# A change to a kernel

A Trainium2 kernel in Tile. Each change is traced through the code before it is run; then its result is given, and at the end why.

## The inputs

From the reference program:

~~~python
D_MODEL = 1024
BATCH = 1
SEQ = 512
DEPTH = 1
HEAD_DIM_A = 64
WIDTH_A = D_MODEL // 2
N_HEADS_A = WIDTH_A // HEAD_DIM_A
HEAD_DIM_B = 64
WIDTH_B = D_MODEL // 2
N_HEADS_B = WIDTH_B // HEAD_DIM_B
CONV_K = 5
CHUNK = 64
N_DIR = 2
N_GROUPS = 4
EXPERTS_PER_GROUP = 8
N_EXPERTS = N_GROUPS * EXPERTS_PER_GROUP
TOP_K = 2
D_EXPERT = D_MODEL // 4
N_MOD = 6
EPS = 1e-6
NEG_INF = -1e30
SPLIT_WIDTHS = (3 * WIDTH_A, WIDTH_A, 2 * N_DIR * N_HEADS_A,
                2 * WIDTH_B, WIDTH_B, WIDTH_B, 2 * N_DIR * N_HEADS_B, 2 * D_MODEL)
D_IN = sum(SPLIT_WIDTHS)
SPLIT_POINTS = tuple(sum(SPLIT_WIDTHS[: i + 1]) for i in range(len(SPLIT_WIDTHS) - 1))
DEPTH_2 = 2
MLA_HEADS = 4
QK_NOPE_DIM = 128
QK_ROPE_DIM = 64
QK_HEAD_DIM = QK_NOPE_DIM + QK_ROPE_DIM
V_HEAD_DIM = 128
Q_LORA_RANK = 256
KV_LORA_RANK = 128
ROPE_THETA = 10000.0
SB_HEADS = 4
SB_HEAD_DIM = 128
D_FF = 2816
CONV_WIDTH = 3
BLOCK_Q = 128
SUB = 16
N_SUB = BLOCK_Q // SUB
MLA_WIDTH = MLA_HEADS * V_HEAD_DIM
def setup_inputs(seed=0):
    out = dict(first_inputs(seed))
    for name, value in second_inputs(seed + 1).items():
        if name != "x":
            out[name + "_2"] = value
    return out
def setup_inputs(seed=0):
    import zlib
    import numpy as np
    out = dict(_drawn_inputs(seed))
    spreads = {}
    factors = {'ada_b': 5.421,
     'norm_mix_g': 8.0,
     'norm_ffn_g': 5.012,
     'gdn_norm_g': 8.0,
     'mlstm_i_bias': 31.403,
     'mlstm_f_bias': 2.734,
     'mlstm_norm_g': 8.0,
     'final_norm_g': 2.78,
     'g_norm1_2': 8.0,
     'b_in_2': 7.641,
     'g_q_lat_2': 8.0,
     'g_kv_lat_2': 8.0,
     'g_q_head_2': 8.0,
     'g_k_head_2': 8.0,
     'g_norm2_2': 6.512,
     'b_conv_2': 7.055}
    for name, (base, spread) in spreads.items():
        noise = np.random.default_rng([zlib.crc32(name.encode()), seed]).standard_normal(out[name].shape)
        drawn = base * np.exp(spread * noise) if base else spread * noise
        out[name] = __import__('jax').numpy.asarray(drawn.astype(out[name].dtype))
    for name, factor in factors.items():
        out[name] = (out[name] * factor).astype(out[name].dtype)
    return out
~~~

## The kernel

This version passes the check below. Parts that the changes do not touch are left out, as marked.

~~~python
import contextlib
import numpy as np
import concourse.bacc as bacc
import concourse.bass as bass
import concourse.tile as tile
from concourse import mybir
from concourse.bass_utils import run_bass_kernel_spmd
F32 = mybir.dt.float32
F32R = mybir.dt.float32r
I32 = mybir.dt.int32
U32 = mybir.dt.uint32
AF = mybir.ActivationFunctionType
OP = mybir.AluOpType
# ... lines 14 to 16 left out
P = 128
T = 512
# ... lines 19 to 21 left out
NEG = -1.0e30
NMAIN, NEXT = 16, 16
# ... lines 24 to 32 left out
    same = (p[:, None] // 64) == (p[None, :] // 64)
# ... lines 34 to 144 left out
class Build:
    def __init__(self, tc, I, O, order=None):
        self.tc, self.nc, self.I, self.O = tc, tc.nc, I, O
# ... lines 148 to 156 left out
    def act(self, out, in_, func, **kw):
        s = _SET.get(func)
        if s is not None and s != self.curset:
            self.nc.scalar.preload_act_table_set(s)
            self.curset = s
        return self.nc.scalar.activation(out, in_, func, **kw)
    def mm(self, out, lhsT, rhs, start=True, stop=True):
        return self.nc.tensor.matmul(out, lhsT, rhs, start=start, stop=stop)
    def tr(self, out, in_, ident):
        return self.nc.tensor.transpose(out, in_, ident)
    def tt(self, out, a, b, op, eng=None):
        return (eng or self.nc.vector).tensor_tensor(out, a, b, op=op)
# ... lines 169 to 173 left out
    def stt(self, out, a, s, b, op0, op1, eng=None):
        return (eng or self.nc.vector).scalar_tensor_tensor(out, a, s, b, op0=op0, op1=op1)
    def dma(self, q, out, in_):
        return getattr(self.nc, q).dma_start(out, in_)
# ... lines 178 to 199 left out
    def setup(self, ctx):
        tc, nc = self.tc, self.nc
        self.gp = ctx.enter_context(tc.tile_pool(name="gp", bufs=1))
        self.ps = ctx.enter_context(tc.tile_pool(name="ps", bufs=1, space=PSUM))
        self.dp = ctx.enter_context(tc.tile_pool(name="dp", bufs=1, space=DRAM))
# ... lines 205 to 225 left out
    def pd(self, name="pd"):
        return self.ps.tile([P, T], F32, tag="d", bufs=self.ps_d, name=name)
    def pc(self, name="pc"):
        return self.ps.tile([P, T], F32, tag="c", bufs=self.ps_c, name=name)
    def segment(self, name, ctx):
        self.wp = ctx.enter_context(self.tc.tile_pool(name="wp_" + name, bufs=1, reuse_waits="tile"))
# ... lines 232 to 235 left out
        t = self.wp.tile([P, nk, n], F32, tag="raw", bufs=self.raw_bufs, name="raw")
# ... lines 237 to 239 left out
    def _sel(self, t, key, sel):
        if sel[0] == "c":
            _, k0, nk, c0, n = sel
            return t[:, k0:k0 + nk, c0:c0 + n], [P, nk, n], None
        if sel[0] == "h":
            _, k0, nk, h0, nh, per, off, w = sel
            v = t[:, k0:k0 + nk, :].rearrange("p k (h e) -> p k h e", e=per)[:, :, h0:h0 + nh, off:off + w]
            return v, [P, nk, nh * w], (nh, w)
        _, c0, n = sel
        v = t[:, :, c0:c0 + n].unsqueeze(2).to_broadcast([P, t.shape[1], 2, n])
        return v, [P, t.shape[1], 2 * n], (2, n)
    def _split(self, idx):
        key, sel = self.order_in[idx] if self.order_in is not None else self.order[idx]
        raw = self.raws[key]
# ... lines 254 to 256 left out
        hi = self.wp.tile([P, 1024], F32R, tag="whi", bufs=self.w_bufs, name="whi")
        lo = self.wp.tile([P, 1024], F32R, tag="wlo", bufs=self.w_bufs, name="wlo")
        n = shape[1] * shape[2]
        hv = hi[:, :n].rearrange("p (k n) -> p k n", k=shape[1])
# ... lines 261 to 266 left out
        eng = self.nc.gpsimd if self.lo_pool[idx % len(self.lo_pool)] else self.nc.vector
        self.tt(lw, src, ho.bitcast(F32), OP.subtract, eng=eng)
# ... lines 269 to 287 left out
        for j, (k, _) in enumerate(self.order_in):
# ... lines 289 to 328 left out
    def fm_g(self, u, j, nk, act, k0=0, ps=None, first=True, last=True, step=2):
        _, hv, lv = u
# ... lines 331 to 337 left out
        ps = self.lead_ps.pop((key, sel), None)
# ... lines 339 to 352 left out
        for _ in self.lead_g(units, act):
# ... lines 354 to 357 left out
        ps = [self.pd() for _ in us]
        nk = us[0][1].shape[1]
        def mm(i, k):
            self.mm3(ps[i], us[i][1][:, k, :], us[i][2][:, k, :], act[0][:, k, :], act[1][:, k, :], k == 0, k == nk - 1)
# ... lines 362 to 376 left out
    def ada(self, w, c, bias, out, groups, eng=None):
# ... lines 378 to 431 left out
    def rsqrt(self, v):
        sh = list(v.shape)
        y, t = [self.gp.tile(sh, F32, tag=f"nr{i}_{sh[1:]}", name=self.nm("nr"), bufs=2) for i in range(2)]
        self.act(t, v, AF.Ln)
        self.act(y, t, AF.Exp, scale=-0.5)
# ... lines 437 to 445 left out
    def stats_sq(self, x, pool=None):
        sq = pool.tile([P, T], F32, tag="sq0", bufs=4, name="sq") if pool else self.gp.tile([P, T], F32, tag="sq", bufs=2, name="sq")
        self.act(sq, x, AF.Square)
        return sq
    def stats_mm(self, ps, k, sq, w=None, n=KD - 1):
# ... lines 451 to 453 left out
        part = self.gp.tile([P, T], F32, tag="sq", bufs=2, name="part")
        self.nc.vector.tensor_copy(part, ps)
        return part
    def stats_cols(self, p2, o, part, sq, w=None):
# ... lines 458 to 467 left out
    def norm_stats(self, xs, pool):
        ps = self.pc("pn")
        for k in range(KD):
            sq = self.stats_sq(xs[k], pool)
# ... lines 472 to 474 left out
    def residual(self, x, ps, g, m, st):
# ... lines 476 to 478 left out
        sq = self.gp.tile([P, T], F32, tag="sq", bufs=2, name="sq")
# ... lines 480 to 485 left out
        ps = self.pc(name)
# ... lines 487 to 501 left out
    def proj_norm(self, *args):
        with self.tc.tile_pool(name="pn", bufs=1, reuse_waits="tile") as pool:
            yield from self.proj_norm_in(pool, *args)
    def proj_norm_in(self, pool, units, act, x, gt, A, B, nxt):
# ... lines 506 to 508 left out
        hi, lo = self.h
# ... lines 510 to 518 left out
        pd = [self.pd() for _ in us]
        def mm(ps, u, a, c, ks):
            for k in ks:
                self.mm3(ps[:, c], u[1][:, k, :], u[2][:, k, :], a[0][:, k, c], a[1][:, k, c], k == 0, k == nk - 1)
        def resid(i, c):
            m = m0 + i
            self.stt(x[:, m, c], pd[i][:, c], gt[:, m:m + 1], x[:, m, c], OP.mult, OP.add)
            sq = pool.tile([P, T // 2], F32, tag="sqh", bufs=5, name="sq")
# ... lines 527 to 582 left out
        pv = [self.pd() for _ in vs]
# ... lines 584 to 606 left out
    def drive(self, main, fill):
        credit = 0.0
        for want in main:
            credit += want or 0.0
            while fill is not None and credit > 0.0:
                try:
                    credit -= next(fill) or 0.0
                except StopIteration:
                    fill = None
# ... lines 616 to 634 left out
    def chain(*gens):
        for g in gens:
            yield from g
    @staticmethod
    def drain(g):
        if g is not None:
            for _ in g:
                pass
    def tok_major(self, w, n0, evac, dim=KD):
        key = (w, 0, KD, n0, 256)
        hi, lo = self.h
        us = [self.unit(key, ("c", kh * 4, 4, 0, 256)) for kh in range(2)]
        for t in range(4):
# ... lines 648 to 651 left out
            for kk in range(KD):
                _, hv, lv = us[kk // 4]
# ... lines 654 to 666 left out
        self.act(out, ps, AF.Copy, scale=self.vc(wname, 2 * nt + j))
# ... lines 668 to 671 left out
    def softplus(self, x, out, mx, tag):
        nc = self.nc
        sh = list(x.shape)
        e, u, l, c = [mx.tile(sh, F32, tag=f"{tag}{i}", name=self.nm(tag)) for i in range(4)]
        self.act(c, x, AF.Abs)
        self.act(e, c, AF.Exp, scale=-1.0)
# ... lines 678 to 689 left out
    def gates(self, mx, gp, tp):
        nc = self.nc
        ps = self.fm(*self.gate_unit, self.h)
# ... lines 693 to 732 left out
        sh = [P, 2, 4, 8]
# ... lines 734 to 751 left out
        for hh in range(2):
            self.mm(pcd[64 * hh:64 * hh + 64, 0:64], self.ones[:, 0:64], gmv[:, :, :, hh])
        self.cds = mx.tile([P, 8, 2, 4], F32, name="cds")
        pv = pcd[:, 0:64].rearrange("p (a d n f) -> p a d n f", a=2, d=2, n=4)
# ... lines 756 to 779 left out
    def gdn_pre(self, qk, v, decay=None):
# ... lines 781 to 788 left out
        sq = [self.stats_sq(qk[:, j, :]) for j in range(2)]
        for j in range(4):
# ... lines 791 to 798 left out
            if j == 2:
                self.drain(decay)
            yield 3.0
    def gdn_decay(self, g, mx):
        nc = self.nc
        hs = slice(4 * g, 4 * g + 4)
# ... lines 805 to 819 left out
    def gdn(self, g, mx, qk, v, Y, Tm, z_d, o_d, side=None, decay=None):
        nc = self.nc
        hs = slice(4 * g, 4 * g + 4)
# ... lines 823 to 844 left out
        for which in range(2):
            pss = [self.pc("pG") for _ in range(2)]
# ... lines 847 to 856 left out
            for d in range(2):
                for hh in range(2):
                    pv = pss[hh].rearrange("p (f x) -> p f x", f=2)
# ... lines 860 to 933 left out
        py = self.pc("pY")
# ... lines 935 to 951 left out
        for d in range(2):
            pss = [self.pc("pw") for _ in range(2)]
            for f in range(2):
                for n2 in range(4):
                    for a in range(2):
                        for hh in range(2):
                            par = hh ^ a
                            r = slice(64 * par, 64 * par + 64)
                            c = (f * 4 + n2) * 64
                            self.mm(pss[par][64 * hh:64 * hh + 64, c:c + 64], Rk[r, d, n2, 2 * f + hh, :], Y[r, d, 2 * f + hh, n2, :])
            for par in range(2):
                dst = wT[:, d].rearrange("p f (n a i) -> p f n a i", n=4, a=2)[:, :, :, par, :]
                src = pss[par].rearrange("p (f n i) -> p f n i", f=2, n=4)
# ... lines 965 to 970 left out
        for s2 in range(4):
            ps = self.pc("pu")
            for x in range(2):
                s = 2 * s2 + x
                for h in range(4):
                    for d in range(2):
                        n = s if d == 0 else 7 - s
                        r = slice(64 * (n % 2), 64 * (n % 2) + 64)
# ... lines 979 to 992 left out
        for s in range(8):
            if s:
                pss = [self.pc("pv") for _ in range(2)]
                for f in range(2):
                    for a in range(2):
                        for d in range(2):
                            hh = d ^ a
                            n = s if d == 0 else 7 - s
                            r = slice(64 * (n % 2), 64 * (n % 2) + 64)
                            k = slice(64 * hh, 64 * hh + 64)
                            self.mm(pss[hh][r, f * 64:f * 64 + 64], wT[k, d, f, 64 * n:64 * n + 64], S[k, s, d, f, :])
                for hh in range(2):
                    v = vn[:, s, hh::2, :]
                    self.tt(v, v, pss[hh][:, 0:128].rearrange("p (f e) -> p f e", f=2), OP.add)
                yield 0.5 + self.step(side)
            if s < 7:
                pss = [self.pc("pS") for _ in range(2)]
                for f in range(2):
                    for a in range(2):
                        for d in range(2):
                            hh = d ^ a
                            h = 2 * f + hh
                            n = s if d == 0 else 7 - s
                            r = slice(64 * (n % 2), 64 * (n % 2) + 64)
                            k = slice(64 * hh, 64 * hh + 64)
                            self.mm(pss[d][k, f * 64:f * 64 + 64], kd[r, d, n // 2, h, :], vn[r, s, h, :])
# ... lines 1019 to 1021 left out
                for d in range(2):
                    p2 = pss[d][:, 0:128].rearrange("p (f e) -> p f e", f=2)
# ... lines 1024 to 1027 left out
                if s == 0:
                    self.act(zf, zf, AF.Silu)
                    self.tt(zf, zf, self.rc("gdn_g").unsqueeze(1).to_broadcast([P, 16, 64]), OP.mult, eng=nc.gpsimd)
                yield 0.5 + self.step(side)
        self.drain(side)
        o = mx.tile([P, 4, 4, 64], F32, tag="kt", name="o")
        for d in range(2):
            pss = [self.pc("pe") for _ in range(2)]
            for n2 in range(4):
                for f in range(2):
                    for a in range(2):
                        for hh in range(2):
                            par = hh ^ a
                            n = 2 * n2 + par
                            s = n if d == 0 else 7 - n
                            k = slice(64 * hh, 64 * hh + 64)
                            c = (n2 * 2 + f) * 64
                            self.mm(pss[hh][64 * par:64 * par + 64, c:c + 64], qT[k, f, 64 * n:64 * n + 64], S[k, s, d, f, :])
            for hh in range(2):
                ec = self.egc[:, d, :, 4 * g + hh:4 * g + 4:2].unsqueeze(3).to_broadcast([P, 4, 2, 64])
                pev = pss[hh].rearrange("p (n f e) -> p n f e", n=4, f=2)
                ov = o[:, :, hh::2, :]
                if d == 0:
                    self.tt(ov, pev, ec, OP.mult)
                else:
# ... lines 1053 to 1055 left out
                    self.tt(ov, ov, tv, OP.add, eng=nc.gpsimd)
            yield 1.0
        for m in range(2):
            pi = self.pc("po")
            for h in range(4):
                for n2 in range(2):
                    for d in range(2):
                        for par in range(2):
                            n = 4 * m + 2 * n2 + par
                            r = slice(64 * par, 64 * par + 64)
# ... lines 1066 to 1071 left out
        sq = mx.tile([P, 16, 64], F32, tag="kd", name="osq")
        of = o.rearrange("p n h e -> p (n h) e")
        self.act(sq, of, AF.Square, scale=0.125)
        ss = mx.tile([P, 16], F32, tag="oss", name="oss")
        nc.vector.tensor_reduce(ss, sq, axis=AX.X, op=OP.add)
# ... lines 1077 to 1081 left out
        for f in range(2):
# ... lines 1083 to 1087 left out
            self.dma("scalar", o_d[:, 2 * g + f, :], st)
            yield 0.5
    def spill_fm(self, w, n0, nm, dram, conv=None, bias=None):
        for m in range(nm):
# ... lines 1092 to 1095 left out
            elif bias is not None:
                self.ts(st, ps, bias[:, m:m + 1], None, OP.add)
# ... lines 1098 to 1113 left out
    def mlstm_gates(self, gp, mp):
# ... lines 1115 to 1119 left out
        self.rcol = gp.tile([P, 2, 4, 8], F32, name="rcol")
        for d in range(2):
            self.tt(self.rcol[:, d], ip[:, :, 8 * d:8 * d + 8], pb[:, 32 * d:32 * d + 32].rearrange("p (n h) -> p n h", n=4),
# ... lines 1123 to 1132 left out
        self.mdram = self.dp.tile([8, 4, 640], F32, name="mdram")
        pe = self.pc("pem")
        for d in range(2):
# ... lines 1136 to 1158 left out
                    self.ts(pk[:, off[a]:off[a] + n], pk[:, off[a - 1]:off[a - 1] + n], br[:, a * P:a * P + 1], None, OP.add)
            for a in range(4):
                o, n, _ = self.span(d, a)
                r = (0, n) if d == 0 else (640 - n, 640)
                self.dma("sync", self.mdram[:, a, r[0]:r[1]], pk[8 * d:8 * d + 8, o:o + n])
            yield 3.0
            for n in range(4):
                self.tr(pe[:, (d * 4 + n) * 16:(d * 4 + n) * 16 + 16], m[:, n * P:(n + 1) * P], self.ident[0:16, 0:16])
        self.em = gp.tile([P, 2, 4, 8], F32, name="em")
        pev = pe[:, 0:128].rearrange("p (d n x) -> p d n x", d=2, n=4)
        for d in range(2):
            self.act(self.em[:, d], pev[:, d, :, 8 * d:8 * d + 8], AF.Exp, scale=-1.0)
    def mlstm_pre(self, tiles, qk_d):
        i = 0
        for t in tiles:
            for j in range(t.shape[1]):
                self.dma("sync", t[:, j, :], qk_d[:, 4 * (i % 2) + i // 2, :])
                i += 1
        yield 0.0
        for t in tiles:
            for j in range(t.shape[1]):
                self.act(t[:, j, :], t[:, j, :], AF.Silu)
            yield 0.0
    def span(self, d, a):
# ... lines 1183 to 1210 stand in the diff
            weights(i)
# ... lines 1212 to 1277 stand in the diff
        self.act(og, og, AF.Exp)
        yield 1.0
        r = self.rstd_of(ss.rearrange("p n h -> p (n h)")).rearrange("p (n h) -> p n h", n=4)
        self.tt(og, og, self.mlg[:, P * f:P * f + P].unsqueeze(1).to_broadcast([P, 4, P]), OP.mult, eng=nc.gpsimd)
        yield 1.0
        self.tt(hs, hs, r.unsqueeze(3).to_broadcast(sh), OP.mult)
        yield 1.0
        hv = hs.rearrange("p n h e -> p n (h e)")
        self.tt(hv, hv, og, OP.mult)
        yield 1.0
        ps = self.pc("pht")
        for n in range(4):
            self.tr(ps[:, n * P:(n + 1) * P], hv[:, n], self.ident)
        self.act(oh[:, f, :], ps, AF.Copy)
        self.tt(ol[:, f, :], ps, oh[:, f, :].bitcast(F32), OP.subtract)
        yield 0.5
    def gate_loads(self, gate_d, c, pool, ahead=3):
        gt = {}
        def get(m):
            for i in range(m, min(m + ahead, KD)):
                if i not in gt:
                    t = gt[i] = pool.tile([P, T], F32, tag=f"mg{c}", bufs=ahead, name="mg")
                    self.dma("sync", t, gate_d[:, KD * c + i, :])
# ... lines 1301 to 1303 left out
    def branch_in(self, src, hi, lo):
        for k in range(4):
            t = self.gp.tile([P, T], F32, tag="mt", bufs=2, name="oat")
            self.dma("sync", t, src[:, k])
            self.split(t, hi[:, k], lo[:, k])
            yield 1.2
        yield 3.0
    def branch_a(self, w, act, ya, gate_d, pool, ahead=3):
        get = self.gate_loads(gate_d, 0, pool, ahead)
        for m in range(KD):
            g = get(m)
            if m % 2 == 0:
                u = self.unit((w, 0, 4, 256 * (m // 2), 256), ("c", 0, 4, 0, 256))
            ps = self.pd()
            yield from self.fm_g(u, m % 2, 4, act, ps=ps)
            if m % 2:
                self.done(u)
            self.stt(ya[m], g, 1.0, ps, OP.add, OP.mult)
    def merge(self, w, act, ya, gate_d, dst, pool):
        get = self.gate_loads(gate_d, 1, pool)
        pend = None
        for m in range(KD):
# ... lines 1326 to 1328 left out
            ps = self.pd()
# ... lines 1330 to 1333 left out
            self.tt(g, g, ya[m], OP.add)
# ... lines 1335 to 1354 left out
    def route_start(self, xp, pool, xT, sh, sc, wrt):
# ... lines 1356 to 1361 left out
        def of_b():
            pb = self.pc("pbw")
            for k in range(KD):
                self.mm(pb[:, 0:36], sh[:, k:k + 1].to_broadcast([P, P]), wrt[:, k, :], k == 0, k == KD - 1)
            nc.vector.tensor_copy(self.bw, pb[:, 0:36])
            pt = self.pc("pbt")
            self.tr(pt[0:KD, 0:P], sh, self.ident)
# ... lines 1369 to 1379 left out
        def ready(k):
# ... lines 1381 to 1393 left out
            else:
                lt = pool.tile([36, T], F32, tag="xa", bufs=2, name="lt")
                self.act(lt, self.plt[0:36, :], AF.Copy)
                pl = self.pl = self.pd("plog")
# ... lines 1398 to 1403 left out
    def route(self, rp):
        nc = self.nc
        tt, ts, red = self.tt, self.ts, nc.vector.tensor_reduce
        t = lambda name, *sh: rp.tile([P] + list(sh), F32, name="rt_" + name)
# ... lines 1408 to 1428 left out
        self.act(x, x, AF.Exp)
# ... lines 1430 to 1437 left out
        oh = t("oh", 2, 4, 32)
        for c, q in ((0, q1), (1, q2)):
            tt(oh[:, c].rearrange("p n (g e) -> p n g e", g=4), q.unsqueeze(2).to_broadcast([P, 4, 4, 8]), gb, OP.mult)
        tt(os[:, 0:4], oh[:, 0], oh[:, 1], OP.add)
        of = os.rearrange("p n e -> p (n e)")
# ... lines 1443 to 1454 left out
        self.act(d, d, AF.Exp)
        side, sgn, off, odd, q4 = t("side", 4), t("sgn", 4), t("off", 4), t("odd", 2, 4), t("q4", 8, 4)
        col, pos, rank, idx, out, fl = [t("k" + s, 2, 4) for s in ("c", "p", "r", "i", "o", "f")]
        ts(side, gi, 2.0, None, OP.is_ge)
# ... lines 1459 to 1461 left out
        nc.vector.reciprocal(pg, pg)
# ... lines 1463 to 1468 left out
        nc.vector.reciprocal(w1, w1)
        dots = [t(f"dots{i}", 2, 4, 32) for i in range(2)]
        L = t("L", 32)
        tt(dots[0], oh, rk.unsqueeze(1).to_broadcast([P, 2, 4, 32]), OP.mult)
# ... lines 1473 to 1479 left out
        tt(dots[1], oh, row(L), OP.mult)
        ts(fl, pos, 64.0, -128.0, OP.is_ge, OP.mult)
# ... lines 1482 to 1487 left out
        hp = [rp.tile([P, 4, P], F32, tag="hp", bufs=2, name="hp") for _ in range(2)]
        tt(hp[0], i128.unsqueeze(1).to_broadcast([P, 4, P]), pos[:, 0].unsqueeze(2).to_broadcast([P, 4, P]), OP.is_equal)
        ts(out, idx, 0.0, 1000.0, OP.is_ge, OP.mult)
# ... lines 1491 to 1497 left out
        hc, hv = t("hc", 8, NMAIN), t("hv", 8, 4, NMAIN)
# ... lines 1499 to 1501 left out
        self.table_rows(hc, hv)
        tt(hp[1], i128.unsqueeze(1).to_broadcast([P, 4, P]), pos[:, 1].unsqueeze(2).to_broadcast([P, 4, P]), OP.is_equal)
        self.table(hp, hv, slice(0, NMAIN))
# ... lines 1505 to 1507 left out
        tt(q4, b4(idx), c4("j128"), OP.is_ge)
# ... lines 1509 to 1517 left out
        tt(dots[0], oh, row(st), OP.mult)
# ... lines 1519 to 1522 left out
    def table_rows(self, hc, hv):
        for c, eng in ((0, None), (1, self.nc.gpsimd)):
            s = slice(4 * c, 4 * c + 4)
            sh = [P, 4, 4, hc.shape[2]]
            self.tt(hv[:, s], hc[:, s].unsqueeze(2).to_broadcast(sh), self.vals[:, s].unsqueeze(3).to_broadcast(sh), OP.mult, eng=eng)
    def table(self, hp, hv, cols):
        pt = self.pc("ptab")
        n = 4 * hv.shape[3]
        for i in range(8):
            self.mm(pt[:, 0:n], hp[i // 4][:, i % 4], hv[:, i].rearrange("p a x -> p (a x)"), i == 0, i == 7)
        pv = pt[:, 0:n].rearrange("p (a x) -> p a x", a=4)
        self.ts(self.ids[:, cols], pv[:, 0, :], OOB, None, OP.add)
        self.nc.vector.tensor_copy(self.tab[:, :, cols], pv)
    def route_extra(self, scratch):
# ... lines 1537 to 1543 left out
        hv = scratch[3][:, 0:32 * NEXT].rearrange("p (i a x) -> p i a x", i=8, a=4)
# ... lines 1545 to 1548 left out
    def route_extra2(self):
        nc = self.nc
        st, nx, hp, hv, scratch = self.ext_in
# ... lines 1552 to 1609 left out
        for py in pys:
# ... lines 1611 to 1615 left out
    def moe_hot(self, tok):
        oh = self.gp.tile([P, T], F32R, tag="sq", bufs=2, name="toh")
# ... lines 1618 to 1627 left out
    def moe_ring(self, mw, wg, wu, wd, gu_bufs, dn_bufs):
# ... lines 1629 to 1645 left out
        def pump(nu, nd, top=99, eng="sync"):
            while queue and top and queue[0][1] < (nd + dn_bufs if queue[0][0] is dn else nu + gu_bufs):
                f, _, e, h = queue.pop(0)
# ... lines 1649 to 1664 left out
    def moe(self, mp, pump, tab_d):
# ... lines 1666 to 1669 left out
        g, xt, ps, s, st, y, oh = {}, {}, {}, {}, {}, {}, {}
# ... lines 1671 to 1685 left out
        pump(0, 0, eng="gpsimd")
# ... lines 1687 to 1719 left out
    def moe_extra(self, mp, mw, wg, wu, wd, tab_d, gu_bufs, dn_bufs):
# ... lines 1721 to 1723 left out
        with tc.For_i(0, n, 1) as i:
# ... lines 1725 to 1747 left out
            oh = self.moe_hot(tab[:, 0:1])
            for h in range(2):
                self.moe_back(ys[h], oh, h, range(4))
    def moe_block(self, xT, gt, wg, wu, wd, gu_bufs=6, dn_bufs=8):
# ... lines 1752 to 1754 left out
        with tc.tile_pool(name="mw", bufs=1, reuse_waits="tile") as mw, tc.tile_pool(name="mg", bufs=1, reuse_waits="tile") as mg:
# ... lines 1756 to 1759 left out
            with tc.tile_pool(name="rp", bufs=1, reuse_waits="tile") as rp:
                self.route(rp)
            with tc.tile_pool(name="mp", bufs=1, reuse_waits="tile") as mp:
                self.moe(mp, pump, tab_d)
                self.moe_extra(mp, mw, wg, wu, wd, tab_d, gu_bufs, dn_bufs)
    def moe_end(self, xT, g, sc, sh):
# ... lines 1766 to 1775 left out
        with tc.tile_pool(name="md", bufs=1, reuse_waits="tile") as mc:
            s1, s2 = self.pc("pn"), self.pc("pn")
            sq = []
# ... lines 1779 to 1792 left out
            parts = [self.gp.tile([P, T], F32, tag="sq", bufs=2, name="part") for _ in range(2)]
# ... lines 1794 to 1798 left out
            pv = p2[:, 0:16].rearrange("p (a i n) -> p i a n", a=2, i=2)
# ... lines 1800 to 1851 left out
        ps = self.pc("prr")
# ... lines 1853 to 1859 left out
        self.act(y, t, AF.Exp, scale=-0.5)
# ... lines 1861 to 1868 left out
        ps = self.pc("pr4")
# ... lines 1870 to 1877 left out
    def split(self, x, hi, lo, eng=None):
        self.act(hi, x, AF.Copy)
        self.tt(lo, x, hi.bitcast(F32), OP.subtract, eng=eng)
# ... lines 1881 to 1894 left out
    def mla(self, l, o):
# ... lines 1896 to 1901 left out
        with self.tc.tile_pool(name="al", bufs=1, reuse_waits="tile") as self.al:
            yield from self.mla_qkv(l, qn, qr, kn, kp, v)
        with self.tc.tile_pool(name="ae", bufs=1, reuse_waits="tile") as self.al:
# ... lines 1905 to 1910 left out
    def mla_qkv(self, l, qn, qr, kn, kp, v):
# ... lines 1912 to 1944 left out
        def proj(key, sel_, act, dst, sq=None):
# ... lines 1946 to 1971 left out
        _, hv, lv = u
# ... lines 1973 to 1995 left out
    def mla_attend(self, qn, qr, kn, kp, v, o):
# ... lines 1997 to 1999 left out
        for h in range(5):
            pp = []
            for n in range(4):
                if h < 4:
# ... lines 2004 to 2015 left out
                    nc.vector.reciprocal(sm, sm)
                    self.ts(e[:, 0:w_], e[:, 0:w_], sm, None, OP.mult)
                    pp.append(e)
                if pend is not None:
                    hp, es = pend
                    if n == 0:
                        po = self.pd("po")
# ... lines 2023 to 2032 left out
                    self.mm(po[:, c:], v[:, n, hp * P:(hp + 1) * P], et[:, c:], n == 0, n == 3)
                    if n == 3:
                        nc.vector.tensor_copy(o[:, hp, :], po)
# ... lines 2036 to 2038 left out
    def rope(self, x, cos, sin):
        ps = self.pc("prot")
# ... lines 2041 to 2045 left out
    def stick(self, q, k, v, o):
        nc, A = self.nc, self.ap
        pend = None
        for h in range(5):
            zs, ls = [], []
            acc = None
            if h < 4:
                for n in (3, 2, 1, 0):
# ... lines 2054 to 2058 left out
                    self.act(e[:, c:], ps[:, c:], AF.Abs)
                    self.act(e[:, c:], e[:, c:], AF.Exp, scale=-1.0)
                    self.act(e[:, c:], e[:, c:], AF.Ln, bias=self.one)
# ... lines 2062 to 2064 left out
                    for x, fill in ((s, 0.0), (e, NEG)):
                        d = x[:, c:c + P]
                        nc.gpsimd.affine_select(d, d, pattern=[[1, P]], compare_op=OP.is_gt, fill=fill, base=0, channel_multiplier=-1)
# ... lines 2068 to 2082 left out
                    self.act(a[:, c:], a[:, c:], AF.Exp)
                    zs.append(a)
            if pend is not None:
                hp, az = pend
                po = self.pd("pso")
                for n in range(4):
                    c = n * P
                    self.mm(po[:, c:], v[:, n, hp * P:(hp + 1) * P], az[3 - n][:, c:], n == 0, n == 3)
                nc.vector.tensor_copy(o[:, hp, :], po)
                yield 1.0
            pend = (h, zs) if h < 4 else None
    def ffn(self, l, xT, gt, yh, yl, pool):
# ... lines 2095 to 2105 left out
        def half(i, which, between):
# ... lines 2107 to 2110 left out
            self.act(t, ps, AF.Identity, scale=self.vc(wc, 88 + j), bias=self.vc(bc, j))
# ... lines 2112 to 2115 left out
        def down(g):
# ... lines 2117 to 2119 left out
            next(lead)
            flush()
            self.drain(lead)
# ... lines 2123 to 2140 left out
    def attention(self, l, fill_extra=None):
        tc, nc = self.tc, self.nc
        hi, lo = self.h
        gate_d = self.dp.tile([P, 16, T], F32, name="gate_d", tag="gate_d", bufs=1)
        with tc.tile_pool(name="ap", bufs=1, reuse_waits="tile") as ap:
# ... lines 2146 to 2148 left out
            fill = self.chain(self.sb_proj(l, q, k, v), self.spill_fm(f"w_in{l}", 1984, 16, gate_d, bias=self.vc(f"b_gate{l}")),
                              self.mark("end"))
            if fill_extra is not None:
                fill = self.weave(fill, fill_extra, 3.9)
            with tc.tile_pool(name="am", bufs=1, reuse_waits="tile") as am:
                self.ap = am
                fill = self.drive(self.mla(l, om), fill)
            with tc.tile_pool(name="as", bufs=1, reuse_waits="tile") as am:
                self.ap = am
                fill = self.drive(self.stick(q, k, v, q), fill)
            self.drain(fill)
            for i in range(4):
                self.split(om[:, i, :], hi[:, i, :], lo[:, i, :])
            for i in range(4):
                self.split(q[:, i, :], hi[:, 4 + i, :], lo[:, 4 + i, :])
        return gate_d
    def merged(self, l, gate_d, yh, yl, gt, xd, xT, A, B):
        tc, nc = self.tc, self.nc
        hi, lo = self.h
        with tc.tile_pool(name="my", bufs=1, reuse_waits="tile") as my:
            ya = my.tile([P, KD, T], F32, name="ya")
            ya = [ya[:, m, :] for m in range(KD)]
            self.drain(self.branch_a(f"wa{l}", (hi[:, 0:4], lo[:, 0:4]), ya, gate_d, my))
            self.drain(self.merge(f"wb{l}", (hi[:, 4:8], lo[:, 4:8]), ya, gate_d, lambda m: (yh[:, m, :], yl[:, m, :]), my))
# ... lines 2173 to 2176 left out
        self.drain(self.proj_norm(units, (yh, yl), xT, gt, A, B, [self.half_of(f"w_up{l}", 2816 * i, 0) for i in range(2)]))
    def new_h(self, ctx):
        self.hp = ctx.enter_context(self.tc.tile_pool(name="hp", bufs=1, reuse_waits="tile"))
# ... lines 2180 to 2182 left out
    def norm_mod(self, xT, g, sc, sh, rstd, pool):
        self.modulate([xT[:, k, :] for k in range(KD)], self.bcast_cols(rstd), self.gain(g, sc), sh, *self.h, pool)
# ... lines 2185 to 2192 left out
    def until(self, fill, name):
        while name not in self.marks:
            next(fill)
    def mixer(self, mod0, mod1, px):
        tc, nc, I, gp, dp = self.tc, self.nc, self.I, self.gp, self.dp
        hi, lo = self.h
        md = lambda i: mod0[:, 8 * i:8 * i + 8]
        ada0 = lambda gs: self.ada("ada0", c1, self.vc("ada_b0"), mod0, gs, nc.gpsimd)
        with tc.tile_pool(name="x0", bufs=1, reuse_waits="tile") as x0:
# ... lines 2202 to 2204 left out
            wa = [x0.tile([P, KD, 256], F32, name=f"wa0_{j}") for j in range(KD)]
            src = I["ada0"][:, 0:2 * D].rearrange("(k p) (s j n) -> j s p k n", p=P, s=2, n=P)
            def pairs(js):
                for j in js:
                    for i in range(2):
                        self.dma("sync", wa[j][:, :, i * P:(i + 1) * P], src[j, i])
# ... lines 2211 to 2217 left out
            first = self.ada_first(wa, c1, self.vc("ada_b0"), mod0, x0)
            next(first)
            next(first)
# ... lines 2221 to 2224 left out
            for k in range(KD):
                next(first)
# ... lines 2227 to 2229 left out
                self.act(hi[:, k, :], x, AF.Identity, bias=b)
                next(first)
                self.stt(lo[:, k, :], x, b, hi[:, k, :].bitcast(F32), OP.add, OP.subtract)
                if k == 1:
                    lead = self.lead_g([self.gate_unit] + [self.half_of("w_in", 0, i) for i in range(2)], self.h, 3)
                    next(lead)
                if k > 2:
                    next(lead)
            self.drain(lead)
            self.lo_pool = lo_pool
        qk_d, v_d, o_d, z_d, oa_d = [dp.tile([P, n, T], F32, name=s) for s, n in
                                     (("qk_d", 8), ("v_d", 4), ("o_d", 4), ("z_d", 4), ("oa_d", 4))]
        mg_d = dp.tile([P, 16, T], F32, name="mg_d")
        cv_d = dp.tile([P, 6, T], F32, name="cv_d")
        self.marks = set()
        ada = self.chain(ada0((1, 2)), self.ada("ada1", c2, self.vc("ada_b1"), mod1, (0,), nc.gpsimd))
        with tc.tile_pool(name="mb", bufs=1, reuse_waits="tile") as mb:
            with tc.tile_pool(name="ms", bufs=1, reuse_waits="tile") as ms:
# ... lines 2248 to 2251 left out
                with tc.tile_pool(name="mq", bufs=1, reuse_waits="tile") as mq:
                    fill = self.drive(self.chain(self.gates(ms, gp, mq), self.mlstm_gates(gp, mq)), self.gdn_proj(0, cv0))
                    self.drain(fill)
                fill = self.weave(self.chain(
                    self.gdn_proj(1, None, cv_d), self.mark("g1"), self.spill_tm("w_in", 1536, 2, z_d),
                    self.spill_fm("w_in", 2080, 8, qk_d, "mconv"), self.spill_tm("w_in", 3104, 2, v_d), self.mark("ml"),
                    self.spill_tm("w_in", 3616, 2, o_d), self.spill_fm("w_in", 4160, 16, mg_d), self.mark("end")), ada, 4.2)
                with tc.tile_pool(name="mx", bufs=1, reuse_waits="tile") as mx:
                    g1 = {}
                    def pre1():
                        self.until(fill, "g1")
                        g1["qk"], g1["v"] = t8(mx, "B8", "gqk1"), t4(mx, "B4", "gv1")
                        self.dma("sync", g1["qk"], cv_d[:, 0:4, :])
                        self.dma("sync", g1["v"], cv_d[:, 4:6, :])
                        yield 0.0
                        yield from self.gdn_pre(g1["qk"], g1["v"])
                    def pre2():
                        self.until(fill, "ml")
                        g1["ml"] = [t8(mb, "A8", "mqk0"), t4(mb, "A4", "mqk1"), t4(mb, "A2", "mqk2")]
                        yield from self.mlstm_pre(g1["ml"], qk_d)
                    sh = [P, 2, 4, 4, 64]
                    Yt = lambda pool, tag: lambda: pool.tile(sh, F32, tag=tag, name="Y")
                    Tt = lambda pool, tag: lambda: pool.tile([P, 32, 32], F32, tag=tag, name="Tm")
                    fill = self.drive(self.chain(
                        self.gdn_pre(qk0, v0, self.gdn_decay(0, mx)),
                        self.gdn(0, mx, qk0, v0, Yt(mx, "B8"), Tt(mx, "B4"), z_d, oa_d, pre1())), fill)
                    fill = self.drive(self.gdn(1, mx, g1["qk"], g1["v"], Yt(mb, "A8"), Tt(mb, "A4"), z_d, oa_d, pre2(), self.gdn_decay(1, mx)), fill)
            qk = [t[:, j, :] for t in g1["ml"] for j in range(t.shape[1])]
            ph = contextlib.ExitStack()
            oh, ol = [ph.enter_context(tc.tile_pool(name=n, bufs=1, side="right", reuse_waits="tile")).tile([P, 4, T], F32R, name=n)
                      for n in ("mhh", "mhl")]
            ya = []
            def place():
# ... lines 2285 to 2291 stand in the diff
            with ph:
                y = Tiles(hi.t[0:4]), Tiles(lo.t[0:4])
                def dst(m):
                    if m >= 4:
                        for i in range(2):
                            y[i].t.append(self.h_tile(i, m, F32R))
                    return [v[:, m, :] for v in y]
                self.drain(self.merge("wb", (oh, ol), ya, mg_d, dst, mr))
            xp = px.enter_context(tc.tile_pool(name="xp", bufs=1, side="right", reuse_waits="tile"))
            xT = self.xT = xp.tile([P, KD, T], F32, name="xT")
            wrt = xp.tile([P, KD, 36], F32, name="wrt")
            self.dma("gpsimd", wrt, I["wr"].rearrange("(k p) e -> p k e", p=P))
            self.load_consts(xp, "t128s")
            for m in range(KD):
                self.dma("sync", xT[:, m, :], I["xT"][m])
            self.drain(self.out_proj("wo", y, md(2), xT, self.route_start(xp, mr, xT, md(3), md(4), wrt)))
        return c2
    def run(self, ctx):
        tc, nc, I, O = self.tc, self.nc, self.I, self.O
        self.setup(ctx)
        ctx.enter_context(tc.manual_schedule())
        gp, dp = self.gp, self.dp
        self.wap = {k: I[k] for k in I}
# ... lines 2315 to 2317 left out
        with contextlib.ExitStack() as px:
            with contextlib.ExitStack() as sg:
                self.segment("mixer", sg)
                self.c2pool = sg.enter_context(tc.tile_pool(name="c2", bufs=1, reuse_waits="tile"))
                self.new_h(sg)
# ... lines 2323 to 2333 left out
        for l in range(2):
            mod = mods[1 + l]
            gate_d = self.attention(l, self.ada("ada1", c2, self.vc("ada_b1"), mods[1], (1, 2), self.nc.gpsimd) if l == 0 else None)
            with tc.tile_pool(name="yp", bufs=1, reuse_waits="tile") as yp:
                yh, yl = [yp.tile([P, KD, T], F32R, name=n) for n in ("fyh", "fyl")]
                with tc.tile_pool(name="xq", bufs=1, reuse_waits="tile") as xq:
# ... lines 2340 to 2345 left out
                    self.drain(ffn)
# ... lines 2347 to 2359 left out
def _program(I):
# ... lines 2361 to 2363 left out
    t = {
# ... lines 2365 to 2368 left out
        "wa": a["w_branch_a"][0], "wb": a["w_branch_b"][0], "wo": a["w_out"][0],
# ... lines 2370 to 2372 left out
    for l in range(2):
        for n, s in (("w_in", "w_in_2"), ("uq", "w_uq_2"), ("ukv", "w_ukv_2"), ("wa", "w_branch_mla_2"),
# ... lines 2375 to 2379 left out
    I = {k: nc.dram_tensor("in_" + k, v.shape, mybir.dt.from_np(v.dtype), kind="ExternalInput").ap() for k, v in arrays.items()}
# ... lines 2381 to 2385 left out
    nc, I, O = _dram(arrays)
# ... lines 2387 to 2392 left out
    nc, I, O = _dram(arrays)
# ... lines 2394 to 2397 left out
~~~

## The check

Each version is built for the chip and then run in the instruction-level simulator with its race detector on. The run must end, and the outputs must be finite and agree with the reference within bounds. A version can fail by a data race, a semaphore race, a deadlock, NaN or inf, wrong values, a read of memory that it has not written, or a refusal by the build. The simulator fills memory that was never written with NaN and refuses most reads of bytes that still belong to an earlier tile. Tile gives a tile its slot at its first write; tiles of one tag take their slots in the order in which the code first writes them, while other ready work may be reordered; a deadlock over slots is found when the kernel is built.

## Change 1, to the kernel above

~~~diff
--- before.py
+++ after.py
@@ -1183,28 +1183,28 @@
         return self.OFF[d][a], (T - P * a if d == 0 else P * (a + 1)), (P * a if d == 0 else 0)
     def mlstm(self, mp, qk, v_d, o_d, oh, ol):
         nc = self.nc
-        steps = [(h, a) for h in range(8) for a in range(4)]
+        steps = [(f, a) for f in range(4) for a in range(4)]
         rowt = {}
         def fetch(i):
             if i < len(steps):
-                h, a = steps[i]
-                t = rowt[i] = mp.tile([P, 640], F32, tag="rowt", bufs=7, name="rowt")
-                self.dma("sync", t, self.mdram[h:h + 1, a, :].to_broadcast([P, 640]))
+                f, a = steps[i]
+                t = rowt[i] = mp.tile([P, 2, 640], F32, tag="rowt", bufs=5, name="rowt")
+                self.dma("scalar", t, self.mdram[2 * f:2 * f + 2, a, :].partition_broadcast(P))
         def weights(i):
             if i < len(steps):
-                h, a = steps[i]
+                f, a = steps[i]
                 t, n = rowt[i], T - P * a
                 for d in range(2):
-                    dg = t[:, T:] if d else t[:, 0:P]
+                    dg = t[:, :, T:] if d else t[:, :, 0:P]
                     sg = -1 if d else 1
-                    nc.gpsimd.affine_select(dg, dg, pattern=[[sg, P]], compare_op=OP.is_ge, fill=NEG, base=0, channel_multiplier=-sg)
-                for d, r in ((0, t[:, 0:n]), (1, t[:, n:])):
-                    self.act(r, r, AF.Exp, bias=self.rcol[:, d, a, h:h + 1])
+                    nc.gpsimd.affine_select(dg, dg, pattern=[[0, 2], [sg, P]], compare_op=OP.is_ge, fill=NEG, base=0, channel_multiplier=-sg)
+                for hh in range(2):
+                    for d, r in ((0, t[:, hh, 0:n]), (1, t[:, hh, n:])):
+                        self.act(r, r, AF.Exp, bias=self.rcol[:, d, a, 2 * f + hh:2 * f + hh + 1])
         va = mp.tile([P, 4, 8, 65], F32, name="va")
-        for i in range(5):
+        for i in range(4):
             fetch(i)
-            if i < 4:
-                self.dma("sync", va[:, i, :, 0:64], v_d[:, i, :].rearrange("p (h e) -> p h e", h=8))
+            self.dma("sync", va[:, i, :, 0:64], v_d[:, i, :].rearrange("p (h e) -> p h e", h=8))
         nc.gpsimd.memset(va[:, :, :, 64:65], 1.0)
         self.mlg = self.big_row(mp, "ml_g")
         for i in range(2):
@@ -1212,66 +1212,73 @@
         out, rope = None, self.rope_tables(mp, self.I["pos"])
         for i in range(len(steps) + 1):
             if i < len(steps):
-                h, a = steps[i]
-                f, k = h // 2, slice(64 * (h % 2), 64 * (h % 2) + 64)
-                ps = self.pc("pqk")
-                self.mm(ps, qk[2 * f + 1][k, a * P:(a + 1) * P], qk[2 * f][k, :])
-                for d in range(2):
-                    _, n, t0 = self.span(d, a)
-                    r = rowt[i][:, 0:n] if d == 0 else rowt[i][:, 640 - n:]
-                    self.stt(r, ps[:, t0:t0 + n], 0.125, r, OP.mult, OP.mult)
+                f, a = steps[i]
+                pss = [self.pc("pqk") for _ in range(2)]
+                for hh in range(2):
+                    k = slice(64 * hh, 64 * hh + 64)
+                    self.mm(pss[hh], qk[2 * f + 1][k, a * P:(a + 1) * P], qk[2 * f][k, :])
+                for hh in range(2):
+                    for d in range(2):
+                        _, n, t0 = self.span(d, a)
+                        r = rowt[i][:, hh, 0:n] if d == 0 else rowt[i][:, hh, 640 - n:]
+                        self.stt(r, pss[hh][:, t0:t0 + n], 0.125, r, OP.mult, OP.mult)
+            fetch(i + 4)
+            weights(i + 2)
+            yield 0.8
             if i > 0:
-                h, a = steps[i - 1]
+                f, a = steps[i - 1]
                 r = rowt.pop(i - 1)
                 if a == 0:
-                    po = [self.pc("pm") for _ in range(2)]
-                    if h % 2 == 0:
-                        hs = mp.tile([P, 4, 2, 64], F32, tag="hs", bufs=2, name="hs")
-                for d in range(2):
-                    for n in range(a, 4) if d == 0 else range(a + 1):
-                        o = P * (n - a) if d == 0 else T - P * a + P * n
-                        self.mm(po[d][:, n * 65:n * 65 + 65], r[:, o:o + P], va[:, a, h, :], a == 0 and n == 0, a == 3 and n == 3)
+                    po = [[self.pc("pm") if hh == 0 else self.pd("pm") for _ in range(2)] for hh in range(2)]
+                for hh in range(2):
+                    for d in range(2):
+                        for n in range(a, 4) if d == 0 else range(a + 1):
+                            o = P * (n - a) if d == 0 else T - P * a + P * n
+                            self.mm(po[hh][d][:, n * 65:n * 65 + 65], r[:, hh, o:o + P], va[:, a, 2 * f + hh, :],
+                                    a == 0 and n == 0, a == 3 and n == 3)
                 if a == 3:
+                    hs = mp.tile([P, 4, 2, 64], F32, tag="hs", bufs=2, name="hs")
+                    den = mp.tile([P, 2, 2, 4], F32, tag="den", bufs=2, name="den")
+                    pv = [[po[hh][d][:, 0:260].rearrange("p (n e) -> p n e", n=4) for d in range(2)] for hh in range(2)]
+                    for hh in range(2):
+                        for d in range(2):
+                            self.act(den[:, hh, d], pv[hh][d][:, :, 64], AF.Abs)
+                    for hh in range(2):
+                        self.tt(den[:, hh], den[:, hh], self.em[:, :, :, 2 * f + hh], OP.max)
+                    nc.vector.reciprocal(den, den)
+                    t = mp.tile([P, 2, 4, 64], F32, tag="hst", bufs=2, name="hst")
                     for d in range(2):
-                        pv = po[d][:, 0:260].rearrange("p (n e) -> p n e", n=4)
-                        den = mp.tile([P, 4], F32, tag="den", bufs=2, name="den")
-                        self.act(den, pv[:, :, 64], AF.Abs)
-                        self.tt(den, den, self.em[:, d, :, h], OP.max)
-                        nc.vector.reciprocal(den, den)
-                        db = den.unsqueeze(2).to_broadcast([P, 4, 64])
-                        if d == 0:
-                            self.tt(hs[:, :, h % 2, :], pv[:, :, 0:64], db, OP.mult)
-                        else:
-                            t = mp.tile([P, 4, 64], F32, tag="hst", bufs=2, name="hst")
-                            self.tt(t, pv[:, :, 0:64], db, OP.mult)
-                            self.tt(hs[:, :, h % 2, :], hs[:, :, h % 2, :], t, OP.add, eng=nc.gpsimd)
-                    if h % 2:
-                        self.drain(out)
-                        out = self.mlstm_out(mp, h // 2, hs, o_d, oh, ol)
-            fetch(i + 5)
-            weights(i + 2)
-            if out is not None:
-                next(out, None)
-            next(rope, None)
-            yield 1.0
+                        for hh in (1, 0):
+                            db = den[:, hh, d].unsqueeze(2).to_broadcast([P, 4, 64])
+                            self.tt(t[:, hh] if d else hs[:, :, hh, :], pv[hh][d][:, :, 0:64], db, OP.mult)
+                    hv = hs.rearrange("p n h e -> p h n e")
+                    self.tt(hv, hv, t, OP.add, eng=nc.gpsimd)
+                    self.drain(out)
+                    out = self.mlstm_out(mp, f, hs, o_d, oh, ol)
+            for _ in range(3):
+                if out is not None:
+                    next(out, None)
+            for _ in range(2):
+                next(rope, None)
+            yield 1.2
         self.drain(rope)
         yield from out
     def mlstm_out(self, mp, f, hs, o_d, oh, ol):
         nc = self.nc
         sh = [P, 4, 2, 64]
-        og = mp.tile([P, 4, P], F32, tag="og", bufs=2, name="og")
+        og = mp.tile([P, 4, P], F32, tag="og", bufs=1, name="og")
         self.dma("sync", og, o_d[:, :, P * f:P * f + P])
         sm, ss = [mp.tile([P, 4, 2], F32, tag=f"ls{i}", bufs=2, name="ls") for i in range(2)]
         nc.vector.tensor_reduce(sm, hs, axis=AX.X, op=OP.add)
         self.ts(sm, sm, 1.0 / 64, None, OP.mult)
         self.tt(hs, hs, sm.unsqueeze(3).to_broadcast(sh), OP.subtract, eng=nc.gpsimd)
         yield 1.0
-        e = mp.tile([P, 4, P], F32, tag="oe", bufs=1, name="oe")
+        e = mp.tile([P, 4, P], F32, tag="hst", bufs=2, name="oe")
         self.act(e, og, AF.Abs)
         self.act(e, e, AF.Exp, scale=-1.0)
         self.act(e, e, AF.Ln, bias=self.one)
         yield 1.0
-        sq = mp.tile(sh, F32, tag="lsq", bufs=1, name="lsq")
+        sq = mp.tile(sh, F32, tag="hst", bufs=2, name="lsq")
         self.act(sq, hs, AF.Square, scale=0.125)
         self.stt(og, og, 0.0, e, OP.min, OP.subtract)
         nc.vector.tensor_reduce(ss, sq, axis=AX.X, op=OP.add)
@@ -2285,7 +2292,7 @@
                 ya.extend(self.h_tile(m % 2, 4 + m // 2, F32) for m in range(KD))
                 yield 0.0
             with tc.tile_pool(name="mp", bufs=1, reuse_waits="tile") as mp:
-                fill = self.chain(fill, self.branch_in(oa_d, hi, lo), place(), self.branch_a("wa", (hi[:, 0:4], lo[:, 0:4]), ya, mg_d, mp))
+                fill = self.chain(fill, self.branch_in(oa_d, hi, lo), place(), self.branch_a("wa", (hi[:, 0:4], lo[:, 0:4]), ya, mg_d, mp, 2))
                 fill = self.drive(self.mlstm(mp, qk, v_d, o_d, oh, ol), fill)
                 self.drain(fill)
         with tc.tile_pool(name="mr", bufs=1, reuse_waits="tile") as mr:
~~~

### Trace

1. The hunks, in order.
 - `steps` becomes 16 pairs `(f, a)`.
 - `rowt` becomes `[P, 2, 640]` with `bufs=5` (was `[P, 640]`, 7). Its DMA moves from `sync` to `scalar` and reads two `mdram` rows.
 - `weights` selects over two heads and runs four Exp calls.
 - The preamble fetches 0..3 (was 0..4).
 - The loop body issues two `pqk` tiles in tag c. It then calls `fetch(i + 4)`, `weights(i + 2)` and `yield 0.8`, and only then the `pm` matmuls. `po` takes two banks of tag c and two of tag d.
 - `den` becomes `[P, 2, 2, 4]`, `hst` becomes `[P, 2, 4, 64]`, and `hs` moves to `a == 3`.
 - `out` is advanced three times per trip and `rope` twice.
 - In `mlstm_out`, `og` has one buffer, and `oe` and `lsq` move to tag `hst`.
 - `branch_a` gets `ahead` 2.

2. Fetch shapes. `self.mdram[2 * f:2 * f + 2, a, :]` is [2, 640]; broadcast over P it is [P, 2, 640], matching `t`. For f = 3 the rows are 6:8 of 8. All eight rows are written by `self.mdram[:, a, r[0]:r[1]]`, in two column ranges. For a = 0, d = 0 fills 0:512 and d = 1 fills 512:640. In bounds.

3. Weights. `t[:, :, T:]` and `t[:, :, 0:P]` are [P, 2, 128], and pattern `[[0, 2], [sg, P]]` has the same counts, so both heads get one triangle. The operand is SBUF on GpSimd, which is legal. The bias column `2 * f + hh` runs 0..7 of 8. For a = 3, `n = 128`, so `0:128` and `128:640` cover the row.

4. Is each `rowt` slot free when its next tile is first written? Run by hand, with the emission order inside one trip being: `pqk` and `stt` on step i, `fetch(i + 4)`, `weights(i + 2)`, `yield 0.8`, `pm` matmuls on step i−1.
 - Preamble: tiles 0, 1, 2, 3 written, four slots.
 - i = 0: `fetch(4)` takes the fifth slot. `if i > 0` is false, so nothing is read out and nothing is released.
 - i = 1: `fetch(5)` is emitted. Tile 0 is still to be read by `self.mm(po[hh][d]..., r[:, hh, o:o + P], ...)`, which stands after the fetch and after the yield. Tiles 1..4 are live too. Five of five are held, and tile 5 is a sixth.
 - Middle, i = 6: tiles 5, 6, 7, 8, 9 are live at `fetch(10)`; tile 5's matmuls come later.
 - i = 11: `fetch(15)` finds 10..14 live. From i = 12 `fetch` does nothing.
 So trips 1 to 11 each demand six tiles from five slots.

5. Did the former order have the same need? There `fetch(i + 5)` followed the matmuls of step i−1, so live tiles were i..i+4 plus the new one: six of seven. The former order never wrote a tile whose slot depended on a later line; the new one does.

6. Can the blocked DMA be passed over? It sits on the scalar queue, and the reader that frees its slot is on TensorE. If all other work could go ahead, the matmuls on tile 0 need `stt` results of i = 0, `va` and `po` banks, all emitted earlier, so the slot could come free. What stands between them is `yield 0.8`: `drive` there pulls `next(fill)`, which emits projection matmuls on TensorE ahead of the `pm` matmuls. The Trainium skill states that ScalarE is strict FIFO and that TensorE's MATMULs run in program order. The `weights(i + 2)` Exp calls, and any ScalarE work of the fill, queue behind the blocked DMA. A fill matmul that needs such ScalarE work then stands before the matmul that frees the slot: a circle. Which engine `_split` uses for `hi` is left out.

7. What does the scheduler do? `run` enters `tc.manual_schedule()`, which points to emission in written order. Taken so, `fetch(5)` wants a slot whose release follows a later instruction, and the build cannot give one. If ready work may move past, the cycle of step 6 is only possible. The first reading is the likelier one, as the ring of `branch_a` is sized for written order: there `gate_loads` holds exactly `ahead` tiles in `ahead` buffers, with the release of m−1 emitted before the load it serves.

8. PSUM. Per trip tag c holds two `pqk`, released by the four `stt` before `po` is first written, plus two `po` for the trips of one f. At i = 4 the two `pqk` of step 4 coexist with the two old `po`: four. Tag d gives two to `po` while `fill` uses `pd` as well. `ps_c` and `ps_d` are left out, so this cannot be closed.

9. Accumulation. For each bank `start` is true only at a = 0, n = 0, emitted first; columns n = 1..3 then find clear bits and overwrite, and later trips add. For d = 1, a = 1, column n = 1 is a first touch and overwrites. The two `pqk` row tiles go to different banks. Sound.

10. Evacuation. `den[:, hh]` is [P, 2, 4] and `self.em[:, :, :, 2 * f + hh]` is [P, 2, 4]. Each multiply reads one PSUM operand; the GpSimd add reads only SBUF (`hv` and `t`, both [P, 2, 4, 64]). All of `hs` and `t` is written before that add.

11. Tag `hst`: is a slot ever held by a later reader? Order t0, e0, sq0, t1, e1. sq0 reuses t0, whose last reader, the GpSimd add, is emitted before `mlstm_out` starts. t1 reuses e0, read last by the `stt` on `og`. `out` is advanced three times in each of its first trips, so that `stt` precedes the next `a == 3`. `og` with one buffer is rewritten only after `self.drain(out)`. Closed.

12. `branch_a` with `ahead` 2: loading m+1 needs the slot of m−1, whose `stt` was emitted in the preceding trip. Closed.

13. Space. `rowt` +7,680 bytes; `og`, `oe`, `lsq` −2,048 each; `hst` +2,048; `mg0` −2,048; `den` +64: near +1.6 KiB. The pool total is not printed, so a refusal stays possible but unproved.

14. Weighing. Shapes, accumulation and the shared `hst` tag hold. The fault is the `rowt` ring: `fetch(i + 4)` now stands ahead of the last read of tile i−1, so six tiles meet five slots from i = 1. The forecast is a slot deadlock, most likely found at build. Lesser risks are the unseen `ps_d` count, which would also end in a deadlock, and SBUF space. A pass would need the scheduler to carry the matmuls past the blocked DMA.

Verdict before the run: it deadlocks (chance of passing: 24 in 100).

### Result

The version deadlocked.

~~~text
DeadlockException: Deadlock detected!
Tile raw_4916 (needed by I-4917, InstDMACopy from kernel.py::177) is waiting for a slot of tag 'raw' (without tag= or offset=, a tile's tag is its name) of pool 'wp_mixer' (bufs=4); all of that tag's slots are held by raw_4366, raw_4521, raw_4746, raw_4755.
Tile pm_4928 (needed by I-4938, InstMatmult from kernel.py::164) is waiting for a slot of tag 'd' of pool 'ps' (bufs=3); all of that tag's slots are held by pd_4757, pd_4918, pm_4927.
Tile rowt_4897 (needed by I-4898, InstDMACopy from kernel.py::177) is waiting for a slot of tag 'rowt' (without tag= or offset=, a tile's tag is its name) of pool 'mp' (bufs=5); all of that tag's slots are held by rowt_4614, rowt_4671, rowt_4719, rowt_4772, rowt_4816.
If the tiles on a line above must be live at the same time, raise bufs= for their tag or give some of them another tag.
  line 2401, in kernel: with tile.TileContext(nc) as tc:
~~~

## Trying a fix

Step 4 found it, and step 6 the circle: rowt_4897, behind I-4898, is the sixth tile while 4614, 4671, 4719, 4772 and 4816 hold `bufs=5`. The freeing matmuls await pm_4928; the reader of pd_4757 and raw_4916's slot likely stand behind I-4898. `fetch(i + 4)` must follow those matmuls.

~~~diff
--- before.py
+++ after.py
@@ -1223,5 +1223,4 @@
                         r = rowt[i][:, hh, 0:n] if d == 0 else rowt[i][:, hh, 640 - n:]
                         self.stt(r, pss[hh][:, t0:t0 + n], 0.125, r, OP.mult, OP.mult)
-            fetch(i + 4)
             weights(i + 2)
             yield 0.8
@@ -1256,4 +1255,5 @@
                     self.drain(out)
                     out = self.mlstm_out(mp, f, hs, o_d, oh, ol)
+            fetch(i + 4)
             for _ in range(3):
                 if out is not None:
~~~

After the matmuls on tile i−1, only tiles i to i+3 are live, so the new one is the fifth of five, and its DMA waits only on earlier lines. Tile i+4 still arrives two trips before its Exp. No space is added. The risk is tag d: `po` takes two of three slots, so a fill that keeps two `pd` tiles open would still deadlock. A pass is the likelier outcome. Chance of passing: 77 in 100.

The patched version passed the check.

The run confirms that fetching after the `pm` matmuls ends the deadlock; it was not run on a chip. The patch cures the fault for the check: demand is five of five. "`fetch(i + 4)` must follow" is too strong: a sixth buffer, if it fits, or `fetch(i + 3)` before `yield 0.8` with a preamble of three tiles, would also meet the count. The guessed readers behind I-4898 stay unproved.

## Why change 1 failed

The rule, from the message and the code: a slot's holder must be released by work that can run while the new tile waits. One slot short is survivable only if the freeing reader needs nothing stuck behind the blocked load; where a = 0 that reader also needs new banks. Before the change, `fetch` followed the last read, with six tiles in seven buffers, and loaded through `sync`.

On a chip. The build stops while the instructions are being ordered, so no program exists and nothing reaches a chip.

The trace in hindsight. Steps 4 and 6 decided it: the six-for-five count, and a circle behind the blocked DMA, whose leg through ScalarE is inferred. The counts of steps 4 and 5 hold on recount, and so does step 13's total.

Step 7 is false in "the build cannot give one" and in calling that reading the likelier: `pd_4918` and `pm_4927`, numbered after `rowt_4897`, hold slots, so work did pass the blocked DMA. The five `rowt` holders are numbered 44 or more apart, while the preamble writes its four tiles with only the `va` loads between them; so the fetch that stuck belongs to a later trip, and `fetch(5)` did get its slot.

Step 6 put the block in TensorE order; the message shows I-4938 waiting for a tag d bank. Its claim that the `po` banks are emitted before the fetch is false: where a = 0, `po` is made after the fetch, in the same trip.

Step 8 rested on the left-out `ps_d`. The message gives bufs=3, and the patched version keeps two `pm` tiles there and passes, so that count alone was no fault. The pass also settles step 13's doubt about space.

To carry over. When a prefetch is moved ahead of the last read of an older tile in the same ring, count the live tiles at the moment of the fetch, the new one included, against `bufs`. If the ring is one short, check what queues behind the blocked load and whether the freeing reader also needs another slot, such as a PSUM bank, that the stuck work holds.
